# A change to a kernel

A Trainium2 kernel in raw Bass. Each change is traced through the code before it is run; then its result is given, and at the end why.

## The inputs

From the reference program:

~~~python
D_MODEL = 1024
BATCH = 1
SEQ = 128
DEPTH = 2
DEC_BATCH = 1
DEC_SEQ = 256
PAST_LEN = 128
GRID_W = 64
A_WIDTH = D_MODEL // 4
B_WIDTH = D_MODEL // 4
C_WIDTH = D_MODEL // 2
MIX_WIDTH = A_WIDTH + B_WIDTH + C_WIDTH
N_HEADS_ATTN = 8
HEAD_DIM = C_WIDTH // N_HEADS_ATTN
POOL_WINDOWS = (2, 4, 8, 16)
N_POOL_GROUPS = 4
POOL_GROUP_C = B_WIDTH // N_POOL_GROUPS
NA_ROWS_MAX = 8
NA_COLS = 16
NA_QB = NA_COLS
NA_KB = 2 * NA_COLS
PEER_HEADS = 8
PEER_KEYS = 128
PEER_EXPERTS = PEER_KEYS * PEER_KEYS
PEER_TOPK = 16
PEER_QDIM = 256
PEER_HALF = PEER_QDIM // 2
PEER_CHUNK = 128
IN_COLS = 3 * A_WIDTH + B_WIDTH + 3 * C_WIDTH
IN_SPLITS = [A_WIDTH, 2 * A_WIDTH, 3 * A_WIDTH, 3 * A_WIDTH + B_WIDTH,
             3 * A_WIDTH + B_WIDTH + C_WIDTH, 3 * A_WIDTH + B_WIDTH + 2 * C_WIDTH]
N_MOD = 6
EPS = 1e-6
NEG_INF = -1e30
kernel_name = 'hybrid_conv_pool_natten_peer_diffusion_step'
_drawn_inputs = setup_inputs
def setup_inputs(seed: int = 0) -> dict:
    key = jax.random.key(seed)
    ks = jax.random.split(key, 21)
    nrm = jax.random.normal
    f32 = jnp.float32
    D = D_MODEL
    return {
        'x_prompt': nrm(ks[0], (BATCH, SEQ, D), f32),
        'x_sample': nrm(ks[1], (DEC_BATCH, DEC_SEQ, D), f32),
        'c': nrm(ks[2], (DEC_BATCH, D), f32),
        'cache_k': nrm(ks[3], (DEC_BATCH, DEPTH, N_HEADS_ATTN, PAST_LEN, HEAD_DIM), f32),
        'cache_v': nrm(ks[4], (DEC_BATCH, DEPTH, N_HEADS_ATTN, PAST_LEN, HEAD_DIM), f32),
        'c_ctx': nrm(ks[5], (D,), f32),
        'norm1_g': 1.0 + 0.1 * nrm(ks[6], (DEPTH, D), f32),
        'norm2_g': 1.0 + 0.1 * nrm(ks[7], (DEPTH, D), f32),
        'w_ada': nrm(ks[8], (DEPTH, D, N_MOD * D), f32) * (0.5 * D ** -0.5),
        'b_ada': 0.02 * nrm(ks[9], (DEPTH, N_MOD * D), f32),
        'w_in': nrm(ks[10], (DEPTH, D, IN_COLS), f32) * D ** -0.5,
        'conv_w': nrm(ks[11], (DEPTH, 3, A_WIDTH), f32) * 3 ** -0.5,
        'pool_w': nrm(ks[12], (DEPTH, N_POOL_GROUPS, POOL_GROUP_C, POOL_GROUP_C), f32) * POOL_GROUP_C ** -0.5,
        'pool_scale': 1.0 + 0.1 * nrm(ks[13], (DEPTH, B_WIDTH), f32),
        'rpb': 0.1 * nrm(ks[14], (DEPTH, N_HEADS_ATTN, 2 * NA_ROWS_MAX - 1, 2 * NA_COLS - 1), f32),
        'w_out': nrm(ks[15], (DEPTH, MIX_WIDTH, D), f32) * MIX_WIDTH ** -0.5,
        'peer_wq': nrm(ks[16], (DEPTH, D, PEER_HEADS * PEER_QDIM), f32) * D ** -0.5,
        'peer_subkeys': nrm(ks[17], (DEPTH, PEER_HEADS, 2, PEER_KEYS, PEER_HALF), f32) * PEER_HALF ** -0.5,
        'peer_u': nrm(ks[18], (DEPTH, PEER_EXPERTS, D), f32) * D ** -0.5,
        'peer_v': nrm(ks[19], (DEPTH, PEER_EXPERTS, D), f32) * 0.5,
        'final_g': 1.0 + 0.1 * nrm(ks[20], (D,), f32),
    }
def setup_inputs(seed=0):
    import zlib
    import numpy as np
    out = dict(_drawn_inputs(seed))
    spreads = {}
    factors = {'rpb': 7.575}
    for name, (base, spread) in spreads.items():
        noise = np.random.default_rng([zlib.crc32(name.encode()), seed]).standard_normal(out[name].shape)
        drawn = base * np.exp(spread * noise) if base else spread * noise
        out[name] = __import__('jax').numpy.asarray(drawn.astype(out[name].dtype))
    for name, factor in factors.items():
        out[name] = (out[name] * factor).astype(out[name].dtype)
    return out
~~~

## The kernel

This version passes the check below. Parts that the changes do not touch are left out, as marked.

~~~python
from contextlib import ExitStack
import numpy as np
import concourse.bass as bass
from concourse import mybir
F32 = mybir.dt.float32
F32R = mybir.dt.float32r
U32 = mybir.dt.uint32
BF16 = mybir.dt.bfloat16
ALU = mybir.AluOpType
ACT = mybir.ActivationFunctionType
AX = mybir.AxisListType
P = 128
D = 1024
# ... lines 14 to 16 left out
T = TCTX + TLAT
TB = T // P
# ... lines 19 to 22 left out
WCOLS = 256
# ... lines 24 to 30 left out
KEYS = TLAT + 128
PAD = 8
PW = T + 4 * PAD
SEG_AT = (PAD, TCTX + 3 * PAD)
PH, TOPK, NK = 8, 16, 128
HP = 2 * PH
NB = NK
G = 4
# ... lines 39 to 46 left out
MOD_UNIT = 26
# ... lines 48 to 54 left out
WR = 4
# ... lines 56 to 64 left out
TOPK_STEPS, GATE_STEPS = 24, 16
SCATTERED = 1
GT = TB - SCATTERED
NS = 32
NSG = P // NS
TD = T - NS
ORDER = (2, 0, 1)
SCAT_AT = ORDER[0] * P
SLOTS = PH * TOPK // NSG
U_RING, U_GROUP, V_RING = 16, 4, 6
V_PAIRS = V_RING // 2
LEAD_STEPS = (0, 16, 0)
TB_AT = (0, 3, 10)
# ... lines 78 to 83 left out
V_FIRST, V_EVERY, V_AHEAD = 24, 7, 10
LATE_OUT = {0: (), 1: (0,), 2: (1,), 3: (2,), 4: (3, 4)}
NORM_AT = (6, 8, 10, 12)
PIECES = 8
# ... lines 88 to 92 left out
        self.sem = ctx.enter_context(nc.semaphore(name))
        self.per, self.credit = per, credit
    def at(self, l, k):
        return l * self.per + (self.credit + k)
class Chain:
    def __init__(self, eng, sig, base, per):
        self.eng, self.sem, self.base, self.per, self.n = eng, sig.sem, base, per, 0
# ... lines 100 to 107 left out
def build(nc, x_t, c_t, c_rows, vecs_t, w_ada, w_mod, w_in, w_out, w_q, subkeys_t, u_t, v_t, u_rows, v_rows, bias_t, pool_t, ck_t, cv_t, consts,
# ... lines 109 to 111 left out
    def at(name, shape, dtype=F32, offset=None):
        size = (2 if dtype == BF16 else 4) * int(np.prod(shape[1:]))
        if offset is None:
            offset = place[0]
            place[0] += -(-size // 32) * 32
        assert offset + size <= nc.sbuf_usable_end, (name, offset + size)
        return nc.alloc_sbuf_tensor_at(name, list(shape), dtype, offset=offset)
# ... lines 119 to 121 left out
    wring = at("wring", [P, WR, KC, WCOLS])
# ... lines 123 to 188 left out
    g_all = at("g_all", [P, NK, P])
# ... lines 190 to 199 left out
    v_hi = at("v_hi", [P, 4, 512], F32R)
    v_lo = at("v_lo", [P, 4, 512], F32R)
    w_hi = at("w_hi", [P, 2 * G, T], F32R)
    w_lo = at("w_lo", [P, 2 * G, T], F32R)
    w32 = at("w32", [P, 2, T])
    gate2 = at("gate2", [P, 2, G, T])
    act2 = at("act2", [P, 2, G, T], offset=h_at)
    acc_at = place[0]
    acc_s = at("acc_s", [P, D])
# ... lines 209 to 221 left out
    v_rows_s = at("v_rows_s", [P, V_RING, D], offset=split_at)
    place[0] = top_at
    pick_s = at("pick_s", [P, 2, SLOTS])
    w_s = at("w_s", [P, SLOTS])
    ps = ctx.enter_context(nc.psum_tensor([P, 8, 512], F32))
    gate_dram = nc.dram_tensor("gate_scratch", (NK, P, T), F32).ap()
# ... lines 228 to 233 left out
    def S(name, per, credit=0):
        return Signal(nc, ctx, name, per, credit)
# ... lines 236 to 294 left out
    sc_mm = S("sc_mm", 4 * TB)
    sc_evac = S("sc_evac", 4 * TB)
    route_ch = S("route_ch", ROUTE_STEPS * TB)
    gexp_in = S("gexp_in", TB)
    gexp_rdy = S("gexp_rdy", TB)
# ... lines 300 to 302 left out
    NQ = GT * GATE_STEPS
    one_rdy = S("one_rdy", NQ)
    gq_mm = S("gq_mm", NQ, credit=1)
    gq_evac = S("gq_evac", NQ, credit=1)
    ghi_rdy = S("ghi_rdy", GT)
    glw_rdy = S("glw_rdy", GT)
    hot_rdy = S("hot_rdy", NQ)
    two_rdy = S("two_rdy", NQ)
    tq_mm = S("tq_mm", NQ, credit=2)
    half_rdy = S("half_rdy", NQ)
    tq_evac = S("tq_evac", NQ, credit=2)
    g_st = [S(f"g_st{i}", 16 * GT, credit=16) for i in range(PIECES)]
    nought_rdy = S("nought_rdy", 0)
    nought_st = S("nought_st", 16 * PIECES)
    hs_rdy = S("hs_rdy", 1)
    xs_mm = S("xs_mm", 1)
    xs_rdy = S("xs_rdy", 1)
    tok_rdy = S("tok_rdy", 1)
    pick_ld = S("pick_ld", 16 * NSG)
    ur_ld = [S(f"ur_ld{i}", 16 * U_GROUP * (SLOTS // U_RING)) for i in range(U_RING // U_GROUP)]
    dot_rdy = S("dot_rdy", SLOTS)
# ... lines 324 to 330 stand in the diff
    sc_rdy = S("sc_rdy", 1)
    sc_st = S("sc_st", 16 * PH * TOPK)
    uhi_rdy = S("uhi_rdy", NB)
    ulo_rdy = S("ulo_rdy", NB)
    h_mm = S("h_mm", NB, credit=2)
    gelu_rdy = S("gelu_rdy", NB, credit=2)
    act_st = [S(f"act_st{i}", 16 * (NB // AR), credit=16) for i in range(AR)]
    ga_ld = [S(f"ga_ld{i}", 32 * (NG // 2)) for i in range(2)]
    w32_rdy = S("w32_rdy", NB)
    whi_rdy = S("whi_rdy", NB)
    wlo_rdy = S("wlo_rdy", NB)
    NV = 2 * NB
    vhi_rdy = S("vhi_rdy", NV)
    vlo_rdy = S("vlo_rdy", NV, credit=4 * G)
    v_mm = S("v_mm", NV, credit=4)
# ... lines 346 to 356 left out
    mod_sum = S("mod_sum", 0)
# ... lines 358 to 365 left out
    def seg_cols(v):
        return slice(SEGS[v][0], SEGS[v][1])
    def sum_bank(N):
        return 2 if N and N % 2 == 0 else 5
    def ada_tile(slot):
        return wring[:, slot].rearrange("p k n -> p (k n)").rearrange("p (k n) -> p k n", k=KC // 2)
# ... lines 372 to 397 left out
    def output_units(eng, unit_step, looped=True):
        for n in range(4 * G):
            unit_step(0, n, False)
        if looped:
            with eng.Fori(1, NG // 2 - 1) as i:
                for n in range(4 * G):
                    unit_step(i, n, False)
        else:
            for i in range(1, NG // 2 - 1):
                for n in range(4 * G):
                    unit_step(i, n, False)
        for n in range(4 * G):
            unit_step(NG // 2 - 1, n, True)
    @block.sync
    def _(sp):
# ... lines 413 to 420 left out
        for l in range(DEPTH):
            for n in range(W_PER[l]):
# ... lines 423 to 431 left out
                if n < WR:
                    sp.wait_ge(vlo_rdy.sem, vlo_rdy.at(l, G * (n + 1 - WR)))
# ... lines 434 to 436 left out
            def load_u(n, slot):
                sp.dma_start(wring[:, slot].rearrange("p k n -> p (k n)"), u_t[l, n]).then_inc(w_ld[slot].sem, 16)
            def store_gates(tb, piece):
                keys = slice(piece * (NK // PIECES), (piece + 1) * (NK // PIECES))
                sp.dma_start(gate_dram[keys, :, bass.ds(ORDER[tb] * P, P)].rearrange("a b t -> b a t"), g_all[:, keys]) \
                  .then_inc(g_st[piece].sem, 16)
# ... lines 443 to 445 left out
            def store_acts(i, s):
                sp.wait_ge(gelu_rdy.sem, gelu_rdy.at(l, 0) + (i * (2 * WR) + 2 * (s - WR)))
                for b in range(2):
                    p = 2 * ((s + 1) % 2) + b
                    sp.dma_start(act_dram[i * (2 * WR) + (2 * (s - WR - 1) + b), :, 0:TD], act_h[:, p, 0:TD]) \
                      .then_inc(act_st[p].sem, 16)
            def more_u(i, gates_of=None, pieces=(), acts=True):
                for s in range(WR):
# ... lines 454 to 457 left out
                    if s < len(pieces):
                        sp.wait_ge(ulo_rdy.sem, ulo_rdy.at(l, 0) + (i * (2 * WR) + 2 * (s + 1 - WR) + 1))
                        store_gates(gates_of, pieces[s])
            more_u(1, acts=False)
            more_u(2)
            def gates_made(tb):
                sp.wait_ge(gq_evac.sem, gq_evac.at(l, (tb - SCATTERED + 1) * GATE_STEPS))
                sp.sem_inc(sp_passed.sem, 1)
                sp.wait_ge(tq_evac.sem, tq_evac.at(l, (tb - SCATTERED + 1) * GATE_STEPS))
                sp.sem_inc(sp_passed.sem, 1)
            for turn in range(3, NB // 8):
                tb = max((b for b in range(SCATTERED, TB) if GATES_END[b] < turn), default=None)
                pieces = GATE_PIECES.get(turn - GATES_END[tb] - 1, ()) if tb is not None else ()
                if pieces and pieces[0] == 0:
                    gates_made(tb)
                more_u(turn, tb, pieces)
            store_acts(NB // (2 * WR), 0)
            def load_ga(g, buf):
                for dst, src in ((gate2, gate_dram), (act2, act_dram)):
                    sp.dma_start(dst[:, buf, :, 0:TD], src[bass.ds(g * G, G), :, 0:TD].rearrange("b e t -> e b t")) \
                      .then_inc(ga_ld[buf].sem, 16)
            def load_v(g, half, slot):
                sp.dma_start(wring[:, slot].rearrange("p k n -> p (k n)"), v_t[l, g, half]).then_inc(w_ld[slot].sem, 16)
            for n in range(WR + 1):
                if n < WR:
                    sp.wait_ge(ulo_rdy.sem, ulo_rdy.at(l, NB + 2 * (n + 1 - WR)))
# ... lines 484 to 493 stand in the diff
                        sp.sem_inc(sp_passed.sem, 1)
                    for sig in act_st:
                        sp.wait_ge(sig.sem, sig.at(l, 16 * (4 * G // AR)))
                        sp.sem_inc(sp_passed.sem, 1)
                    sp.wait_ge(sc_st.sem, sc_st.at(l, 16 * PH * TOPK))
                    sp.sem_inc(sp_passed.sem, 1)
                    load_ga(0, 0)
                    sp.wait_ge(g_st[2].sem, g_st[2].at(l, 16 * GT))
                    sp.sem_inc(sp_passed.sem, 1)
                    load_ga(1, 1)
            def group_loads(g, n, ga=True):
                if ga:
                    sp.wait_ge(w32_rdy.sem, l * NB + (g - 1) * G)
                    load_ga(g, n)
                for half in range(2):
# ... lines 509 to 516 stand in the diff
                sp.wait_ge(sig.sem, sig.at(l, 16 * GT))
                sp.sem_inc(sp_passed.sem, 1)
            for sig in act_st:
                sp.wait_ge(sig.sem, sig.at(l, 16 * (NB // AR)))
                sp.sem_inc(sp_passed.sem, 1)
            with sp.Fori(2, NG // 2) as i:
                for n in range(2):
                    group_loads(i * 2 + n, n)
        for part_, (done, count, blocks) in enumerate(((yv_rdy, 2, slice(0, 2)), (yv_rdy, 4, slice(2, 4)),
                                                       (yv_rdy, 6, slice(4, 6)), (yp_rdy, 2, slice(6, 8)))):
# ... lines 527 to 530 left out
    def _(pool):
# ... lines 532 to 534 left out
                pool.wait_ge(dot_rdy.sem, dot_rdy.at(l, k - U_RING + 1))
            pool.indirect_dma_start(u_rows_s[:, k % U_RING], None, u_rows,
                                    bass.IndirectOffsetOnAxis(ap=pick_s[:, 0, k:k + 1].bitcast(U32), axis=0)) \
                .then_inc(ur_ld[k % U_RING // U_GROUP].sem, 16)
        def load_rows(l, s):
            if s >= V_RING:
                pool.wait_ge(as_rdy.sem, as_rdy.at(l, s - V_RING + 1))
# ... lines 542 to 554 stand in the diff
            ch = Chain(pool, mod_ch, 0, 3)
            pool.wait_ge(mod_sum.sem, 4 * N_MOD)
            ch.then(nc.gpsimd.tensor_tensor(mods[1][:], mods[1][:],
                                            vec_all[:, 1, 0:6 * KC].unsqueeze(2).to_broadcast([P, 6 * KC, 2]), ALU.add))
            for which, (scale, gain) in enumerate(((SC1, ROW_G1), (SC2, ROW_G2))):
                last = nc.gpsimd.tensor_scalar(gs[1][:, which], mods[1][:, scale:scale + KC], 1.0, None, ALU.add)
            ch.then(last)
            for which, (scale, gain) in enumerate(((SC1, ROW_G1), (SC2, ROW_G2))):
# ... lines 563 to 568 left out
        def squares_added(N):
            pool.wait_ge(sq_rdy.sem, N * KC + 1)
            for k in range(1, KC):
# ... lines 572 to 574 left out
                nc.gpsimd.tensor_tensor(h[:, 0], h[:, 0], h[:, k], ALU.add).then_inc(sa_rdy.sem, 1)
        for l in range(DEPTH):
# ... lines 577 to 601 left out
            for piece in range(PIECES):
                keys = slice(piece * (NK // PIECES), (piece + 1) * (NK // PIECES))
                pool.dma_start(gate_dram[keys, :, SCAT_AT:TD].rearrange("a b t -> b a t"),
                               nought[:, 0:P - NS].unsqueeze(1).to_broadcast([P, NK // PIECES, P - NS])).then_inc(nought_st.sem, 16)
            pool.wait_ge(nought_st.sem, nought_st.at(l, 16 * PIECES))
# ... lines 607 to 610 left out
            nc.gpsimd.tensor_copy(h_s[:].rearrange("p k (g t) -> p k g t", t=NS),
                                  h[:, :, TD:T].unsqueeze(2).to_broadcast([P, KC, NSG, NS])).then_inc(hs_rdy.sem, 1)
            pool.wait_ge(tok_rdy.sem, tok_rdy.at(l, 1))
            pool.sem_inc(pool_passed.sem, 1)
            for g in range(NSG):
                pool.dma_start(pick_s[g * NS:(g + 1) * NS], tok[P - NS:P, :, g * SLOTS:(g + 1) * SLOTS]).then_inc(pick_ld.sem, 16)
            pool.wait_ge(pick_ld.sem, pick_ld.at(l, 16 * NSG))
# ... lines 618 to 622 left out
            for n in range(PH):
                for k in range(TOPK):
                    j = n * TOPK + k
                    if j % 2 == 0 and U_RING + j // 2 < SLOTS:
                        picked_rows(l, U_RING + j // 2)
                    pool.indirect_dma_start(gate_cells, bass.IndirectOffsetOnAxis(ap=scat_i[0:P - NS, j:j + 1], axis=0),
                                            scat_g[0:P - NS, j:j + 1], None, compute_op=ALU.add).then_inc(sc_st.sem, 16)
# ... lines 630 to 632 left out
            pool.wait_ge(h_mm.sem, h_mm.at(l, NB))
            for sig in g_st:
                pool.wait_ge(sig.sem, sig.at(l, 16 * GT))
            pool.sem_inc(pool_passed.sem, 1)
            nc.gpsimd.tensor_tensor(sel[:], ident[:, 0:NS], ident[:, NS:2 * NS], ALU.add).then_inc(sel_rdy.sem, 1)
            for g in range(2, NSG):
                pool.wait_ge(sel_rdy.sem, sel_rdy.at(l, g - 1))
                nc.gpsimd.tensor_tensor(sel[:], sel[:], ident[:, g * NS:(g + 1) * NS], ALU.add).then_inc(sel_rdy.sem, 1)
# ... lines 641 to 647 left out
            for at_ in range(NV):
                n, rest = divmod(at_ - MOD_UNIT, 9)
                if l == 0 and rest == 0 and 2 <= n + 1 < N_MOD:
                    pool.wait_ge(mod_sum.sem, 4 * n)
                    load_mod(n + 1)
                n, rest = divmod(at_ - V_FIRST + V_AHEAD, V_EVERY)
                if rest == 0 and n % 2 == 0 and 0 <= n < SLOTS:
# ... lines 655 to 663 stand in the diff
        for k in range(6, KC):
            nc.gpsimd.tensor_tensor(x[:, k], x[:, k], w32[:, k - 6], ALU.mult).then_inc(yp_rdy.sem, 1)
    @block.tensor
    def _(pe):
        for sig in (gq_mm, tq_mm, h_mm, v_mm):
            pe.sem_inc(sig.sem, sig.credit)
        def sums(N):
# ... lines 671 to 679 left out
        for l in range(DEPTH):
# ... lines 681 to 683 left out
            def tile_in(n):
                pe.wait_ge(w_ld[n % WR].sem, w_ld[n % WR].at(l, 16 * (n // WR + 1)))
                return wring[:, n % WR]
            def modulation(n, t, banks):
                tile_in(n)
                w = ada_tile(n % WR)
                cols, half = divmod(t, 2)
                out = slice((cols % 4) * P, (cols % 4 + 1) * P)
                for k in range(KC // 2):
                    for j in range(4):
                        last = nc.tensor.matmul(ps[32 * j:32 * j + 32, banks[cols // 4], out],
# ... lines 695 to 698 left out
            def modulation_turned(part_, banks):
                pe.wait_ge(ada_evac.sem, ada_evac.at(l, part_ + 1))
                for i, bank in enumerate(banks):
                    for k in range(4):
                        at_ = (4 * i + k) * P
                        last = nc.tensor.transpose(ps[:, bank, k * P:(k + 1) * P], mod_raw[:, at_:at_ + P], ident)
# ... lines 705 to 709 left out
            def columns_split(M):
                pe.wait_ge(cl_rdy.sem, cl_rdy.at(l, M + 1))
# ... lines 712 to 787 left out
            for n in range(NU + 1):
# ... lines 789 to 804 left out
                if n >= 1:
                    m = n - 1
                    head, b, blocks, _ = unit(m)
                    pair = slice((head // 2) * P, (head // 2 + 1) * P)
# ... lines 809 to 852 left out
            for tb in range(TB):
# ... lines 854 to 858 left out
                pe.wait_ge(sc_evac.sem, sc_evac.at(l, 4 * TB))
# ... lines 860 to 863 left out
                for g in range(GATE_STEPS):
# ... lines 865 to 867 left out
                    pe.wait_ge(gq_evac.sem, Q + 1)
# ... lines 869 to 873 left out
                    pe.wait_ge(tq_evac.sem, Q + 1)
# ... lines 875 to 880 left out
            def unit_step(i, n, last_units):
                M = l * NV + (i * (4 * G) + n)
# ... lines 883 to 886 left out
                if last_units and n == 2 * G:
                    pe.wait_ge(sel_rdy.sem, sel_rdy.at(l, NSG - 1))
                    pe.wait_ge(as_rdy.sem, as_rdy.at(l, SLOTS))
# ... lines 890 to 892 left out
                pe.wait_ge(vlo_rdy.sem, M + (len(blocks) + vlo_rdy.credit))
                pe.wait_ge(wlo_rdy.sem, l * NB + (i * (2 * G) + (group * G + blocks[-1] + 1)))
                first = isinstance(i, int) and i == 0
                opening = first and n in (0, G)
                if first and n == G:
                    pe.wait_ge(gelu_rdy.sem, gelu_rdy.at(l, NB))
                for c in range(KC // 2):
                    d = slice(c * P, (c + 1) * P)
                    for of in blocks:
                        for k, (w, v) in enumerate(((w_hi, v_lo), (w_hi, v_hi), (w_lo, v_hi))):
                            cols = slice(0, T if opening and k == 0 else TD)
# ... lines 904 to 908 left out
                last.then_inc(v_mm.sem, len(blocks))
            pe.wait_ge(gq_evac.sem, gq_evac.at(l, NQ))
            pe.wait_ge(tq_evac.sem, tq_evac.at(l, NQ))
# ... lines 912 to 914 left out
        pe.wait_ge(xa_evac.sem, xa_evac.at(DEPTH, TB - KC))
# ... lines 916 to 926 left out
    def _(act):
# ... lines 928 to 942 left out
        def high(l, i, src, pair):
            blocks = slice(2 * pair, 2 * pair + 2)
            nc.scalar.copy(h_hi[:, blocks, 0:T], src[:, blocks]).then_inc(sh_rdy.sem, 1)
        def shift_high(l, which, hi):
            shift = (SH1, SH2)[which]
            nc.scalar.copy(hi[:, :, T:TS], mods[l][:, shift:shift + KC]).then_inc(gh_rdy.sem, 1)
        def scaled_high(l, which, hi, k):
            for v in range(2):
                last = nc.scalar.activation(hi[:, k, seg_cols(v)], x[:, k, seg_cols(v)], ACT.Copy,
                                            scale=gs[l][:, which, k, v:v + 1])
            last.then_inc(gh_rdy.sem, 1)
        def columns_high(l, M):
            n = split_tile(l, M)
            act.wait_ge(w_ld[n % WR].sem, w_ld[n % WR].at(l, 16 * (n // WR + 1)))
            nc.scalar.copy(u_hi[:, M % 2], split_source(l, M)).then_inc(ch_rdy.sem, 1)
        def norm(l, pair):
            k = 2 * pair
            act.wait_ge(xn_rdy.sem, xn_rdy.at(l, pair + 1))
            for v in range(2):
                last = nc.scalar.activation(h[:, k, seg_cols(v)], h[:, k, seg_cols(v)], ACT.Identity,
                                            scale=gs[l][:, 1, k, v:v + 1], bias=mods[l][:, SH2 + k, v:v + 1])
            last.then_inc(h_rdy.sem, 1)
            act.wait_ge(h_rdy.sem, h_rdy.at(l, pair + 1))
            act.wait_ge(hv_rdy.sem, hv_rdy.at(l, pair + 1))
# ... lines 967 to 971 left out
        for l in range(DEPTH):
            act.wait_ge(x_ld.sem, 16)
            if l == 0:
# ... lines 975 to 977 left out
                nc.scalar.copy(mod_raw[:, 0:4 * P], ps[:, 6]).then_inc(ada_evac.sem, 1)
# ... lines 979 to 984 left out
            def project_out(m):
# ... lines 986 to 988 left out
                for v in range(2):
                    cols = seg_cols(v)
# ... lines 991 to 1003 left out
            for m in range(2 * N_IN):
# ... lines 1005 to 1011 left out
                for i in ((m - 17,) if 17 <= m < 19 else (2, 3) if m == 19 else ()):
                    act.wait_ge(vt_mm.sem, vt_mm.at(l, i + 1))
                    nc.scalar.copy(vN[:, :, i * P:(i + 1) * P],
                                   ps[:, 2 + i % 2, 0:T].rearrange("p (b n) -> p b n", b=TB)).then_inc(vt_evac.sem, 1)
            for n in range(NU + 2):
# ... lines 1017 to 1023 left out
                if n < NU:
                    keys = P if unit(n)[1] == 0 else KEYS
# ... lines 1026 to 1034 left out
                if 1 <= n <= NU:
                    m = n - 1
                    cols = unit(m)[2] * P
# ... lines 1038 to 1040 left out
                    nc.scalar.copy(prT[:, m % 2].rearrange("p k q -> p (k q)")[:, 0:cols],
                                   ps[:, 2 + m % 2, 0:cols]).then_inc(t_evac.sem, 1)
# ... lines 1043 to 1101 left out
            def last_gelu(jb):
                act.wait_ge(h_mm.sem, l * NB + (jb * 8 + h_mm.credit))
                act.wait_ge(act_st[AR - 1].sem, act_st[AR - 1].at(l, 0) + (jb * (8 // AR) - 1) * 16)
                nc.scalar.activation(act_h[:, AR - 1, 0:TD], ps[:, 7, 0:TD], ACT.Gelu_apprx_tanh).then_inc(gelu_rdy.sem, 1)
            for tb in range(TB):
                for s in range(LEAD_STEPS[tb] + TOPK_STEPS):
                    hidden_step(TB_AT[tb], s, gelu=s > 0 or 0 < tb <= SCATTERED)
                    if tb == 1 and s == 0:
                        act.wait_ge(tok_rdy.sem, tok_rdy.at(l, 1))
                        act.wait_ge(xs_mm.sem, xs_mm.at(l, 1))
                        nc.scalar.copy(x_s[:], ps[:, 4:6].rearrange("p b n -> p (b n)")).then_inc(xs_rdy.sem, 1)
                    if s == LEAD_STEPS[tb] + EXP_STEP:
                        act.wait_ge(gexp_in.sem, l * TB + tb + 1)
# ... lines 1115 to 1117 left out
                B = l * GT + tb - SCATTERED
                if tb == 1:
                    act.wait_ge(dot_rdy.sem, dot_rdy.at(l, SLOTS))
                    nc.scalar.activation(w_s[:], w_s[:], ACT.Gelu_apprx_tanh).then_inc(sg_rdy.sem, 1)
                act.wait_ge(pk_mm.sem, B + 1)
                nc.scalar.copy(pickT[:].rearrange("p k t -> p (k t)"), ps[:, 2, 0:3 * P]).then_inc(pk_evac.sem, 1)
                nc.scalar.copy(gate_hi[:], ps[:, 2, 2 * P:3 * P]).then_inc(ghi_rdy.sem, 1)
                for sig in g_st:
                    act.wait_ge(sig.sem, sig.at(l, 0) + (tb - SCATTERED) * 16)
                    act.sem_inc(act_passed.sem, 1)
                for g in range(GATE_STEPS):
                    Q = B * GATE_STEPS + g
                    hidden_step(GATES_AT[tb], g)
                    if g == 0:
                        act.wait_ge(glw_rdy.sem, B + 1)
                    act.wait_ge(hot_rdy.sem, Q + 1)
                    for k in range(4):
                        t = 8 * g + 4 + k
                        hot = two_b[g % 2][:, k, 1].bitcast(F32)
                        if k < 2:
                            nc.scalar.activation(two_b[g % 2][:, k, 0], hot, ACT.Copy, scale=gate_hi[:, t:t + 1].bitcast(F32))
                        last = nc.scalar.activation(two_b[g % 2][:, k, 1], hot, ACT.Copy, scale=gate_lo[:, t:t + 1])
                    last.then_inc(two_rdy.sem, 1)
                    act.wait_ge(gq_mm.sem, Q + (1 + gq_mm.credit))
                    nc.scalar.copy(g_all[:, :, 8 * g:8 * g + 4],
# ... lines 1143 to 1161 stand in the diff
            act.wait_ge(sc_st.sem, sc_st.at(l, 16 * PH * TOPK))
# ... lines 1163 to 1188 stand in the diff
                        nc.scalar.activation(c_b[:], c_b[:], ACT.Silu).then_inc(cb_rdy.sem, 1)
                if last_units and l + 1 < DEPTH:
                    if n in (9, 10):
                        columns_high(l + 1, n - 9)
                    if n == 11:
                        mods_wait(act, l + 1, 0)
                        act.wait_ge(as_rdy.sem, as_rdy.at(l, SLOTS))
# ... lines 1196 to 1200 left out
                if last_units and l + 1 == DEPTH and n == 13:
                    root_table()
                    squares(xa_evac, DEPTH, -KC)
            output_units(act, unit_step, looped=False)
# ... lines 1205 to 1207 left out
        for k in range(6, KC):
            last = nc.scalar.activation(w32[:, k - 6], ps[:, TB + 1, 0:T], ACT.Copy, scale=vec_all[:, 0, ROW_FG + k:ROW_FG + k + 1])
        last.then_inc(fb_rdy.sem, 1)
    @block.vector
    def _(dve):
        for sig in (tq_evac, xo_evac, vlo_rdy, xa_evac, pj_mul, pq_mul):
            dve.sem_inc(sig.sem, sig.credit)
        V = nc.vector
        def inverse_root(N, between=None):
# ... lines 1217 to 1219 left out
            V.tensor_scalar(var, ps[:, sum_bank(N), 0:T], 1.0 / D, EPS, ALU.mult, ALU.add).then_inc(var_rdy.sem, 1)
# ... lines 1221 to 1226 left out
            ch.then(V.tensor_scalar(t, t, -0.5, 1.5, ALU.mult, ALU.add))
# ... lines 1228 to 1236 left out
        def gains(l, pair):
            k = 2 * pair + 1
            dve.wait_ge(xn_rdy.sem, xn_rdy.at(l, pair + 1))
# ... lines 1240 to 1254 left out
        def columns_low(l, M):
            dve.wait_ge(ch_rdy.sem, ch_rdy.at(l, M + 1))
# ... lines 1257 to 1264 left out
        def first_added(l, k):
            if k < KC // 2:
                dve.wait_ge(v_mm.sem, v_mm.at(l - 1, NV - G))
            elif k + 1 < KC:
                dve.wait_ge(xa_mm.sem, xa_mm.at(l - 1, k + 1 - KC // 2))
            else:
                dve.wait_ge(v_mm.sem, v_mm.at(l - 1, NV))
# ... lines 1272 to 1275 left out
        def inverse_root_rows():
# ... lines 1277 to 1279 left out
            V.tensor_scalar(var.unsqueeze(2), ps[:, 0:TB, 0:1], 1.0 / D, EPS, ALU.mult, ALU.add).then_inc(var_rdy.sem, 1)
# ... lines 1281 to 1290 left out
        for l in range(DEPTH):
            def modulation(which, banks, scale, gain):
# ... lines 1293 to 1300 left out
                V.scalar_tensor_tensor(gs[0][:, which], mods[0][:, scale:scale + KC], 1.0,
                                       vec_all[:, 0, gain:gain + KC].unsqueeze(2).to_broadcast([P, KC, 2]),
                                       ALU.add, ALU.mult).then_inc(mods_rdy.sem, 1)
            def low(i, src, pair):
                blocks = slice(2 * pair, 2 * pair + 2)
                dve.wait_ge(sh_rdy.sem, sh_rdy.at(l, 4 * i + pair + 1))
# ... lines 1307 to 1373 left out
            for v, (lo, hi) in enumerate(SEGS):
                cols = slice(SEG_AT[v], SEG_AT[v] + hi - lo)
# ... lines 1376 to 1379 left out
            for v, (lo, hi) in enumerate(SEGS):
                cols = slice(SEG_AT[v], SEG_AT[v] + hi - lo)
# ... lines 1382 to 1391 left out
            for n in range(NU + 1):
                if n < NU:
                    head, b, _, _ = unit(n)
                    keys = P if b == 0 else KEYS
# ... lines 1396 to 1409 left out
                if n >= 1:
                    m = n - 1
                    keys = P if unit(m)[1] == 0 else KEYS
# ... lines 1413 to 1435 left out
            for m in range(1, HP):
# ... lines 1437 to 1439 left out
                if m in NORM_AT:
                    pair = NORM_AT.index(m)
# ... lines 1442 to 1463 left out
            for tb in range(TB):
# ... lines 1465 to 1473 left out
                B = l * TB + tb
                ch = Chain(dve, route_ch, B * ROUTE_STEPS, ROUTE_STEPS)
                at_ = TB_AT[tb] + LEAD_STEPS[tb] // 8
# ... lines 1477 to 1569 left out
                dve.wait_ge(gexp_rdy.sem, B + 1)
# ... lines 1571 to 1574 left out
                if tb < SCATTERED:
# ... lines 1576 to 1582 left out
                    V.tensor_scalar(tok[:, 0].bitcast(U32), picked[:, 0], float(l * NB * P), None, ALU.add).then_inc(tok_rdy.sem, 1)
# ... lines 1584 to 1597 left out
                B = l * GT + tb - SCATTERED
                dve.wait_ge(pk_evac.sem, B + 1)
                dve.sem_inc(dve_passed.sem, 1)
                dve.wait_ge(ghi_rdy.sem, B + 1)
                V.tensor_tensor(gate_lo[:], pickT[:, 2], gate_hi[:].bitcast(F32), ALU.subtract).then_inc(glw_rdy.sem, 1)
                def one_hots(Q, g):
                    tokens = slice(8 * g + 4, 8 * g + 8)
# ... lines 1605 to 1614 left out
                def halves_added(Q, g):
                    to = g_all[:, :, 8 * g + 4:8 * g + 8]
                    dve.wait_ge(half_rdy.sem, Q + 1)
                    V.tensor_tensor(to, two_halves(g)[:, 1], to, ALU.add).then_inc(tq_evac.sem, 1)
                if tb == 1:
                    dve.wait_ge(sg_rdy.sem, sg_rdy.at(l, 1))
                    V.tensor_tensor(w_s[:], w_s[:], pick_s[:, 1], ALU.mult).then_inc(ws_rdy.sem, 1)
                one_hots(B * GATE_STEPS, 0)
                for g in range(GATE_STEPS):
                    Q = B * GATE_STEPS + g
# ... lines 1625 to 1633 left out
                        halves_added(Q - 1, g - 1)
                    if g + 1 < GATE_STEPS:
                        one_hots(Q + 1, g + 1)
                    hidden_step(GATES_AT[tb], g)
                halves_added(B * GATE_STEPS + (GATE_STEPS - 1), GATE_STEPS - 1)
            for s in range(NB - 8 - 8 * GATES_END[-1]):
                hidden_step(GATES_END[-1], s)
# ... lines 1641 to 1689 stand in the diff
                            .then_inc(mod_sum.sem, 1)
                if last_units and l + 1 < DEPTH:
                    if n in (10, 11):
                        columns_low(l + 1, n - 10)
                    if n == 11:
                        mods_wait(dve, l + 1, 0)
                        shift_low(l + 1, 0, g1_hi, g1_lo)
                if last_units and n == 13:
                    for k in range(KC):
                        first_added(l + 1, k)
                        if k and l + 1 < DEPTH:
# ... lines 1701 to 1707 stand in the diff
            V.scalar_tensor_tensor(x[:, k], x[:, k], vec_all[:, 0, ROW_FG + k:ROW_FG + k + 1], ps[:, TB, 0:T],
                                   ALU.mult, ALU.mult).then_inc(yv_rdy.sem, 1)
    ctx.close()
def constants():
    out = np.zeros((P, NCONST), np.float32)
    out[:, C_ID:C_ID + P] = np.eye(P)
    out[:, C_ONE:C_ONE + P] = 1.0
# ... lines 1715 to 1728 left out
    row = k // GRID - q // GRID + 7
# ... lines 1730 to 1734 left out
def laid_out(x_prompt, x_sample, c, cache_k, cache_v, c_ctx, norm1_g, norm2_g, w_ada, b_ada, w_in, conv_w, pool_w,
# ... lines 1736 to 1744 left out
    sk = peer_subkeys.reshape(DEPTH, 2, 8, NK, P).transpose(0, 1, 4, 2, 3).reshape(DEPTH, 2, P, -1)
    u_t = peer_u.reshape(DEPTH, NB // 2, 2, P, KC, P).transpose(0, 1, 5, 2, 4, 3).reshape(DEPTH, NB // 2, P, -1)
# ... lines 1747 to 1771 left out
    for name, shape in OUTS:
# ... lines 1773 to 1780 left out
~~~

## The check

Each version is built for the chip and then run in the instruction-level simulator with its race detector on. The run must end, and the outputs must be finite and agree with the reference within bounds. A version can fail by a data race, a semaphore race, a deadlock, NaN or inf, wrong values, a read of memory that it has not written, or a refusal by the build. The simulator fills memory that was never written with NaN and refuses most reads of bytes that still belong to an earlier tile.

## Change 1, to the kernel above

~~~diff
--- before.py
+++ after.py
@@ -324,7 +324,6 @@
     sg_rdy = S("sg_rdy", 1)
     ws_rdy = S("ws_rdy", 1)
     vr_ld = [S(f"vr_ld{i}", 32 * len(range(i, SLOTS // 2, V_PAIRS))) for i in range(V_PAIRS)]
-    vs_rdy = S("vs_rdy", SLOTS)
     sel_rdy = S("sel_rdy", NSG - 1)
     as_rdy = S("as_rdy", SLOTS)
     sc_ch = S("sc_ch", 4)
@@ -484,10 +483,6 @@
                     load_v(n // 2, n % 2, n)
                 if n:
                     store_acts(NB // (2 * WR), n)
-                if n == 0:
-                    gates_made(TB - 1)
-                    for piece in range(3):
-                        store_gates(TB - 1, piece)
                 if n == 1:
                     for sig in g_st[:2]:
                         sp.wait_ge(sig.sem, sig.at(l, 16 * GT))
@@ -509,8 +504,6 @@
                     slot = 2 * n + half
                     sp.wait_ge(vlo_rdy.sem, l * NV + (g * (2 * G) + (G * (half - 3) + vlo_rdy.credit)))
                     load_v(g, half, slot)
-            for piece in range(3, PIECES):
-                store_gates(TB - 1, piece)
             for n in range(2):
                 group_loads(2 + n, n)
             for sig in g_st[3:]:
@@ -542,13 +535,6 @@
             pool.indirect_dma_start(v_rows_s[:, s % V_RING], None, v_rows,
                                     bass.IndirectOffsetOnAxis(ap=pick_s[:, 0, s:s + 1].bitcast(U32), axis=0)) \
                 .then_inc(vr_ld[s // 2 % V_PAIRS].sem, 16)
-        def expert_row(l, s):
-            pool.wait_ge(vs_rdy.sem, vs_rdy.at(l, s + 1))
-            if s == 0:
-                nc.gpsimd.tensor_copy(acc_s[:], v_rows_s[:, 0]).then_inc(as_rdy.sem, 1)
-            else:
-                pool.wait_ge(as_rdy.sem, as_rdy.at(l, s))
-                nc.gpsimd.tensor_tensor(acc_s[:], v_rows_s[:, s % V_RING], acc_s[:], ALU.add).then_inc(as_rdy.sem, 1)
         def load_mod(n):
             pool.dma_start(mod_w[:, n % 2].rearrange("p r k -> p (r k)"), w_mod[n]).then_inc(mod_ld[n % 2].sem, 16)
         def next_modulation():
@@ -655,9 +641,6 @@
                     pool.wait_ge(v_mm.sem, v_mm.at(l, at_))
                     load_rows(l, n)
                     load_rows(l, n + 1)
-                n, rest = divmod(at_ - V_FIRST - 1, V_EVERY)
-                if rest == 0 and 0 <= n < SLOTS:
-                    expert_row(l, n)
             if l == 0:
                 next_modulation()
         pool.wait_ge(fb_rdy.sem, 1)
@@ -1143,19 +1126,26 @@
                                    ps[:, 0].rearrange("p (t i) -> p i t", t=4)).then_inc(gq_evac.sem, 1)
                     act.wait_ge(tq_mm.sem, Q + (1 + tq_mm.credit))
                     nc.scalar.copy(g_all[:, :, 8 * g + 4:8 * g + 8], two_halves(g)[:, 0]).then_inc(half_rdy.sem, 1)
+                if tb + 1 == TB:
+                    act.wait_ge(tq_evac.sem, tq_evac.at(l, NQ))
+                    act.wait_ge(gq_evac.sem, gq_evac.at(l, NQ))
+                    for piece in range(PIECES):
+                        keys = slice(piece * (NK // PIECES), (piece + 1) * (NK // PIECES))
+                        act.dma_start(gate_dram[keys, :, ORDER[tb] * P:(ORDER[tb] + 1) * P].rearrange("a b t -> b a t"), g_all[:, keys]) \
+                            .then_inc(g_st[piece].sem, 16)
                 last_gelu(GATES_END[tb])
             def v_hi_step(i, n, lap=0):
                 M = l * NV + (i * (4 * G) + n)
                 n = n % (4 * G)
                 tile = n // G
                 act.wait_ge(w_ld[tile].sem, (i + (l * FILLS + (W_PER[l] + U_PER) // WR + 1 + lap)) * 16)
-                act.wait_ge(v_mm.sem, M + 1)
-                nc.scalar.copy(v_hi[:, n % 4], wring[:, tile].rearrange("p k n -> p (k n)")
-                               [:, (n % G) * 512:(n % G + 1) * 512]).then_inc(vhi_rdy.sem, 1)
-            def w_hi_step(B, at_, p):
-                act.wait_ge(w32_rdy.sem, l * NB + (B + 1))
+                act.wait_ge(v_mm.sem, M + 2)
+                nc.scalar.copy(v_hi[:, n % 4:n % 4 + 2].rearrange("p a n -> p (a n)"), wring[:, tile].rearrange("p k n -> p (k n)")
+                               [:, (n % G) * 512:(n % G + 2) * 512]).then_inc(vhi_rdy.sem, 2)
+            def w_hi_step(B, at_):
+                act.wait_ge(w32_rdy.sem, l * NB + (B + 2))
                 cols = slice(0, T if isinstance(B, int) and B == 0 else TD)
-                nc.scalar.copy(w_hi[:, at_, cols], w32[:, p, cols]).then_inc(whi_rdy.sem, 1)
+                nc.scalar.copy(w_hi[:, at_:at_ + 2, cols], w32[:, :, cols]).then_inc(whi_rdy.sem, 2)
             plain = NB - 8 - 8 * GATES_END[-1]
             for s in range(plain):
                 hidden_step(GATES_END[-1], s, gelu=s > 0)
@@ -1163,26 +1153,19 @@
             act.sem_inc(act_passed.sem, 1)
             for s in range(8):
                 if s == 7:
-                    w_hi_step(0, 0, 0)
-                    w_hi_step(1, 1, 1)
+                    w_hi_step(0, 0)
                 hidden_step(NB // 8 - 1, s, split=s < 7, gelu=s > 0 or plain > 0)
-                if s in (5, 6):
-                    v_hi_step(0, s - 5)
-            for b in range(2, G):
-                w_hi_step(b, b, b % 2)
+                if s == 6:
+                    v_hi_step(0, 0)
+            w_hi_step(2, 2)
             last_gelu(NB // 8)
             def unit_step(i, n, last_units):
-                if not (last_units and n >= 4 * G - 2):
+                if n % 2 == 0 and not (last_units and n >= 4 * G - 2):
                     v_hi_step(i, n + 2, (n + 2) // (4 * G))
-                if n % 2 == 0 and not (last_units and n >= 2 * G):
+                if n % 4 == 0 and not (last_units and n >= 2 * G):
                     b = n // 2 + G
-                    w_hi_step(i * (2 * G) + b, b % (2 * G), b % 2)
+                    w_hi_step(i * (2 * G) + b, b % (2 * G))
                 at_ = i * (4 * G) + n
-                s, rest = divmod(at_ - V_FIRST, V_EVERY)
-                if rest == 0 and 0 <= s < SLOTS:
-                    b, pair = s % V_RING, vr_ld[s // 2 % V_PAIRS]
-                    act.wait_ge(pair.sem, pair.at(l, 32 * (s // V_RING + 1)))
-                    nc.scalar.activation(v_rows_s[:, b], v_rows_s[:, b], ACT.Copy, scale=w_s[:, s:s + 1]).then_inc(vs_rdy.sem, 1)
                 if l == 0:
                     if at_ == MOD_UNIT - 4:
                         act.wait_ge(cb_ld.sem, 16)
@@ -1641,49 +1624,63 @@
             def v_lo_step(i, n):
                 M = l * NV + (i * (4 * G) + n)
                 n = n % (4 * G)
-                dve.wait_ge(vhi_rdy.sem, M + 1)
-                V.tensor_tensor(v_lo[:, n % 4], wring[:, n // G].rearrange("p k n -> p (k n)")
-                                [:, (n % G) * 512:(n % G + 1) * 512], v_hi[:, n % 4].bitcast(F32),
-                                ALU.subtract).then_inc(vlo_rdy.sem, 1)
-            def w_mult(B, buf, b, p):
-                V.tensor_tensor(w32[:, p, 0:TD], act2[:, buf, b, 0:TD], gate2[:, buf, b, 0:TD], ALU.mult).then_inc(w32_rdy.sem, 1)
-            def w_lo_step(B, at_, p):
-                dve.wait_ge(whi_rdy.sem, l * NB + (B + 1))
-                V.tensor_tensor(w_lo[:, at_, 0:TD], w32[:, p, 0:TD], w_hi[:, at_, 0:TD].bitcast(F32), ALU.subtract) \
-                    .then_inc(wlo_rdy.sem, 1)
+                dve.wait_ge(vhi_rdy.sem, M + 2)
+                V.tensor_tensor(v_lo[:, n % 4:n % 4 + 2].rearrange("p a n -> p (a n)"), wring[:, n // G].rearrange("p k n -> p (k n)")
+                                [:, (n % G) * 512:(n % G + 2) * 512],
+                                v_hi[:, n % 4:n % 4 + 2].rearrange("p a n -> p (a n)").bitcast(F32),
+                                ALU.subtract).then_inc(vlo_rdy.sem, 2)
+            def w_mult(B, buf, b):
+                if B:
+                    dve.wait_ge(wlo_rdy.sem, l * NB + B)
+                V.tensor_tensor(w32[:, :, 0:TD], act2[:, buf, b:b + 2, 0:TD], gate2[:, buf, b:b + 2, 0:TD], ALU.mult).then_inc(w32_rdy.sem, 2)
+            def w_lo_step(B, at_):
+                dve.wait_ge(whi_rdy.sem, l * NB + (B + 2))
+                V.tensor_tensor(w_lo[:, at_:at_ + 2, 0:TD], w32[:, :, 0:TD], w_hi[:, at_:at_ + 2, 0:TD].bitcast(F32), ALU.subtract) \
+                    .then_inc(wlo_rdy.sem, 2)
+            def expert_row(s):
+                b, pair = s % V_RING, vr_ld[s // 2 % V_PAIRS]
+                dve.wait_ge(pair.sem, pair.at(l, 32 * (s // V_RING + 1)))
+                if s == 0:
+                    dve.wait_ge(sel_rdy.sem, sel_rdy.at(l, NSG - 1))
+                    V.tensor_scalar(acc_s[:], v_rows_s[:, b], w_s[:, s:s + 1], None, ALU.mult).then_inc(as_rdy.sem, 1)
+                else:
+                    dve.wait_ge(as_rdy.sem, as_rdy.at(l, s))
+                    V.scalar_tensor_tensor(acc_s[:], v_rows_s[:, b], w_s[:, s:s + 1], acc_s[:], ALU.mult, ALU.add) \
+                        .then_inc(as_rdy.sem, 1)
             for s in range(7):
                 hidden_step(NB // 8 - 1, s)
-                if s in (5, 6):
-                    v_lo_step(0, s - 5)
+                if s == 6:
+                    v_lo_step(0, 0)
             dve.wait_ge(ga_ld[0].sem, ga_ld[0].at(l, 32))
-            V.memset(w32[:, 0, TD:T], 0.0)
+            V.memset(w32[:, :, TD:T], 0.0)
             for b in range(0, G, 2):
-                if b:
-                    dve.wait_ge(wlo_rdy.sem, wlo_rdy.at(l, b))
-                w_mult(b, 0, b, 0)
-                w_mult(b + 1, 0, b + 1, 1)
-                w_lo_step(b, b, 0)
-                w_lo_step(b + 1, b + 1, 1)
+                w_mult(b, 0, b)
+                w_lo_step(b, b)
             dve.wait_ge(wlo_rdy.sem, wlo_rdy.at(l, G))
             dve.sem_inc(dve_passed.sem, 1)
             def unit_step(i, n, last_units):
-                next_w = n % 2 == 0 and not (last_units and n >= 2 * G)
+                next_w = n % 4 == 0 and not (last_units and n >= 2 * G)
                 b = n // 2 + G
                 B = i * (2 * G) + b
                 if next_w:
                     buf = (b // G) % 2
                     if b % G == 0:
                         dve.wait_ge(ga_ld[buf].sem, (l * (NG // 2) + (i + (b // (2 * G) + 1))) * 32)
-                    w_mult(B, buf, b % G, b % 2)
-                if not (last_units and n >= 4 * G - 2):
+                    w_mult(B, buf, b % G)
+                if n % 2 == 0 and not (last_units and n >= 4 * G - 2):
                     v_lo_step(i, n + 2)
                 if next_w:
-                    w_lo_step(B, b % (2 * G), b % 2)
+                    w_lo_step(B, b % (2 * G))
+                s, rest = divmod(i * (4 * G) + n - V_FIRST, V_EVERY)
+                if rest == 0 and 0 <= s < SLOTS:
+                    expert_row(s)
                 if l == 0:
                     m = MOD_AT.get(i * (4 * G) + n)
                     if m is not None:
                         if m == 0:
                             dve.wait_ge(cb_rdy.sem, 1)
+                        else:
+                            dve.wait_ge(mod_sum.sem, m)
                         dve.wait_ge(mod_ld[m // 4 % 2].sem, 16 * (m // 8 + 1))
                         V.tensor_tensor_reduce(mod_p[:], mod_w[:, m // 4 % 2, m // 2 % 2], c_b[:, m % 2], 1.0, 0.0,
                                                ALU.mult, ALU.add, mods[1][:, m // 2, m % 2:m % 2 + 1]) \
@@ -1701,7 +1698,7 @@
                             first_low(l + 1, k - 1)
                     if l + 1 < DEPTH:
                         first_low(l + 1, KC - 1)
-            output_units(dve, unit_step, looped=l > 0)
+            output_units(dve, unit_step, looped=False)
         inverse_root_rows()
         dve.wait_ge(fb_mm.sem, 1)
         for k in range(6):
~~~

### Trace

**Step 1. Hunks in order.**
- 324: semaphore `vs_rdy` is removed.
- 484, 509: SP no longer runs `gates_made(TB - 1)` or `store_gates(TB - 1, 0..7)`. This touches `g_st`, `gate_dram`, `g_all` and `sp_passed`.
- 542, 655: GpSimd loses `expert_row` (`acc_s`, `as_rdy`, `v_rows_s`).
- 1143: ACT stores the last block's gates after waits on `tq_evac` and `gq_evac`. `v_hi_step` and `w_hi_step` handle two slots and increment by 2.
- 1163: the ACT call sites are paired, and the scaling of `v_rows_s` is removed.
- 1641: `v_lo_step`, `w_mult` and `w_lo_step` are paired. `expert_row` moves to DVE, the memset covers both halves of `w32`, and a `mod_sum` wait is added.
- 1701: the DVE units are unrolled.

Constants: NB = 128, G = 4, NV = 256, SLOTS = 128 // 4 = 32, TB = 3, GT = 2, TD = 352, NQ = 32.

**Step 2. Gate stores on ACT.** Block tb = 2 goes to columns `ORDER[2] * P` = 128..255, the same as before.
- `g_all` is written by the ACT copies (`gq_evac`) and by DVE `halves_added` (`tq_evac`, after `half_rdy`). Both are waited at `at(l, NQ)`, which equals the old `(2 - 1 + 1) * 16` = 32.
- Each `g_st[piece]` still receives 32 per layer.
- Could the tb = 1 store and the tb = 2 store be in flight together on one semaphore? ACT waits `sig.at(l, 0) + (tb - SCATTERED) * 16` on every `g_st` before tb = 2 starts. That value is credit plus 16, the completed tb = 1 store, so they cannot.
- SP still waits `16 * GT` on `g_st[:2]`, `g_st[2]` and `g_st[3:]` before loading gates. Group 2 needs keys 8..11, which lie in piece 0 of 16 keys.
- The removed SP waits on `gq_evac` and `tq_evac` guarded only these stores. No wait on `sp_passed` is printed.

**Step 3. Paired `v_hi` and `v_lo`.** Call arguments are n = 0 and then n + 2 with n even, so `n % 4` and `n % G` are 0 or 2. The slices are 0:2 or 2:4, 1024 columns of a 2048-column `wring` slot, and both units of a pair share one tile.
- Do the slots get overwritten early? With `v_mm` credit 4, raw M + 2 means M − 2 units are finished, which is units up to M − 3. Slots for M and M + 1 last held M − 4 and M − 3, so both are free.
- The layer base has the same form as before: `per` is NV and the credit is added once.
- PE increments by `len(blocks)` per matmul batch, and its definition is left out. With single units, ACT at unit 0 calls M = 2 and waits 4, the credit. At M = 4 it waits 6, which needs units 0 and 1, produced in the prologue. With batches of two the values are also even and reached.
- A batch of four could not have passed the old wait M + 1 at M = 5 with the slots in use. The counts are therefore reachable.
- `v_lo_step` waits `vhi_rdy` M + 2, so it follows ACT's wait on `v_mm`.
- The last call is i = 15, n = 12, giving M = 254 and units 254 and 255. The totals stay at 256.
- SP waits on `vlo_rdy` at multiples of G plus a credit of 16, all even values.

**Step 4. Paired `w32`, `w_hi`, `w_lo`.** n = 0, 4, 8, 12 give b = 4, 6, 8, 10, so B = 8i + 4, 6, 8, 10 and at_ = 4, 6, 0, 2. With the prologue's 0 and 2, every even B is covered. In the last trip n = 0 and 4 give 124 and 126, so the total is 128.
- `w_mult(B)` waits `wlo_rdy` at l·128 + B, which is the previous pair's `w_lo_step`. That step waited `whi_rdy`, so both readers of `w32` are finished.
- `if B:` needs an integer, and `looped=False` supplies one.
- Is `w_hi` overwritten while PE reads it? Take n = 8, where blocks 8 and 9 go into slots 0 and 1. Group 0 is read by units 0..7.
- ACT's preceding `v_hi_step(i, 10)` waits raw 12, which is 8 units finished. That covers all of group 0, and the wait comes earlier on ACT's queue.
- At n = 0 of trip 1, slots 4 and 5 need units 8..15. There M = 18, the wait is 20, and 16 units are finished, which is sufficient.
- `w_lo_step` inherits this order through `whi_rdy`.

**Step 5. The memset.** `w_hi_step(0, 0)` now copies columns 0:384 of both `w32` halves, and `V.memset(w32[:, :, TD:T], 0.0)` writes columns 352:384 of both.
- The memset carries no increment. ACT waits `w32_rdy` 2, raised by the next DVE instruction.
- The Trainium skill, "PSUM — Partial Sum Buffer", states that the VectorE queue is strict FIFO, so the later instruction's completion increment covers the memset.
- Could an earlier reader of `w32[:, 1, TD:T]` still be active? In layer 1 the previous reader is layer 0's first ACT copy, which is ordered by the `whi_rdy` waits long before.
- Which earlier uses in the same layer share those bytes cannot be read from the printed lines.

**Step 6. `ga_ld` buffers.** For n = 0, b = 4 gives buf 1 with wait (i + 1)·32. For n = 8, b = 8 gives buf 0 with wait (i + 2)·32. Both are unchanged. SP reloads after `w32_rdy` ≥ (g − 1)·4, a value the steps of 2 hit exactly.

**Step 7. `expert_row` on DVE.** Row s runs at unit 24 + 7s, and s = 31 runs at unit 241, before PE's wait on `as_rdy` 32 at unit 248.
- Loads for rows n and n + 1 go out at at_ = 14 + 7n, after `v_mm` reaches at_.
- For n = 6, at_ = 56 and `load_rows(7)` waits `as_rdy` 2. Row 1 runs at unit 31, so there is no cycle. For n = 30, at_ = 224 needs row 25, run at unit 199.
- DVE at unit 24 needs the loads at unit 14, which need only earlier units.
- The pair wait 32·(s // 6 + 1) covers both DMAs. The next fill of that pair waits `as_rdy` for row s − 6 and row s − 5 separately. By `as_rdy` alone, row 6 could therefore load and increment pair 0 after row 0 is done, while row 1's wait on 32 is outstanding.
- Is that a semaphore race? Row 0's instruction followed a wait on the same value 32, and the load follows `as_rdy` 1. The value was already passed in order, which closes the question.
- `acc_s` is chained by `as_rdy`.
- The first write waits `sel_rdy` at NSG − 1. GpSimd raises that after its waits on `h_mm` and `g_st`, so DVE inherits what GpSimd knew, including anything sharing the bytes at `acc_at`. The last stores behind `g_st`, those of tb = 2, are issued by ACT before the units, so no cycle forms.
- `w_s` is last written by DVE at tb = 1 (`ws_rdy`) and is now read by DVE as a pointer scalar. The Trainium skill, "VectorE: DVE Perf Modes", warns of stale same-engine reads and says an intervening operation removes them.
- A semaphore chain from `ws_rdy` is not printed explicitly. However, the later `tq_evac` increments lead through ACT's store, `g_st` and `sel_rdy` back to DVE's wait.
- All operands are fp32 in SBUF and start at partition 0.

**Step 8. `mod_sum` wait.** The m-th reduce waits for m earlier increments, all from DVE in layer 0. This orders the writes to `mod_p` and is reachable if m rises in order. `MOD_AT` is left out.

**Step 9. Weighing.** No count mismatch, cycle or uncovered overwrite was found. The riskiest new access is DVE's read of `w_s` and its first write of `acc_s`, which `dve.wait_ge(sel_rdy.sem, sel_rdy.at(l, NSG - 1))` closes. Next is the paired `w_hi` overwrite, closed by `act.wait_ge(v_mm.sem, M + 2)`. Remaining risk lies in unprinted lines. The forecast is a pass.

Verdict before the run: it passes the check (chance of passing: 66 in 100).

### Result

The version passed the check. It also gave the right result on a Trainium2 chip.

## Why change 1 passed

A near version failed with a data race:

~~~text
RaceCondition: Single-core race (core 0)
WRITE(mod_p_127) without proper synchronization with prior op WRITE(mod_p_127) which is DVE instruction #1254, but this WRITE is only synchronized with DVE instructions through #1251.
Prior Instruction I-22222 : DVE TENSOR_TENSOR_REDUCE wait:S[mod_ld0]>=16 out=[dt.float32@mod_p_127_set:[[1024, 128], [1, 1024]], dt.float32@mods_next_58_set+1:[[96, 128], [1, 1]]] in=[dt.float32@mod_w_126_set:[[4096, 128], [1, 1024]], dt.float32@c_b_125_set+1024:[[2048, 128], [1, 1024]], 0, 1] isa_opcode=174 verify=True op_name=TENSOR_TENSOR_REDUCE rd1_en=True subdim=0 shape=CustomDveShape.TTSS imm2=0.0 row=1 perf_max=0 stateful=False 
[cut]
~~~

From that version to this one:

~~~diff
--- before.py
+++ after.py
@@ -1680,4 +1680,6 @@
                         if m == 0:
                             dve.wait_ge(cb_rdy.sem, 1)
+                        else:
+                            dve.wait_ge(mod_sum.sem, m)
                         dve.wait_ge(mod_ld[m // 4 % 2].sem, 16 * (m // 8 + 1))
                         V.tensor_tensor_reduce(mod_p[:], mod_w[:, m // 4 % 2, m // 2 % 2], c_b[:, m % 2], 1.0, 0.0,
~~~

The place most exposed was the run of `V.tensor_tensor_reduce(mod_p[:], ...)` in layer 0: every trip writes the same `mod_p`. The near version lacked `dve.wait_ge(mod_sum.sem, m)` and was refused: two DVE writes of `mod_p`, the later synchronized only "through #1251" while the prior is #1254. The deciding rule comes from the message: queue order on DVE does not order two writes; a wait or an explicit drain must. The Trainium skill, "VectorE: DVE Perf Modes", measures only same-engine read-after-write, so the message is stricter.

The passing kernel has the same reduce without that wait. There `w_mult` ran in every even unit, ACT's `w_hi_step` waited on its `w32_rdy`, and `w_lo_step` in the same unit waited on `whi_rdy`. A reduce in an even unit was thus ordered after all DVE work before that unit's `w_mult`, the reduces of earlier units included. Pairing leaves this chain in every fourth unit only (`n % 4 == 0`). The chain over `v_mm` is no nearer: in both versions it reaches back, at the wait on `vhi_rdy` in unit u, only to about unit u − 4. Reduces two units apart therefore likely lost their order. The message fits this: after a `w_mult` at #1251 come `v_lo_step`, `w_lo_step` and then a reduce at #1254, if only such instructions are counted. `MOD_AT` is not printed, so the spacing is unconfirmed.

The added wait names the previous reduce directly: each reduce does `.then_inc(mod_sum.sem, 1)`, so value m means reduce m − 1 has completed. The near version on a chip: not run.

The trace in hindsight. Right outcome; the main risk was under-ranked. Step 8 decided it ("This orders the writes to `mod_p`") without asking what ordered them before; step 9 ranked other accesses higher. The pass settles that m rises in order.

Step 5's reason goes further than its page, which gives queue order only, but its conclusion holds: the message's "through #1251" counts a waited increment as covering the earlier instructions of that engine, and the run accepted the memset. What queue order does not replace is the wait itself.

Step 7, "Row 0's instruction followed a wait", closes only row 6's load; row 7's waits `as_rdy` 2, after row 1.

Step 3's remark that a batch of four "could not have passed the old wait" is false: units 0..3 fill the four slots and raise `v_mm` to 8, past the 6 that M = 5 waits for. The new waits are met by such a batch too, so its conclusion stands.

Steps 3 (`blocks`), 7 (`acc_at` sharing) and 8 (`MOD_AT`) rested on left-out lines.

To carry over. When steps on one engine other than TensorE are paired or thinned, list the repeated writes to one scratch buffer between them (here `mod_p`) and recount which wait or explicit drain still orders each write after the last; the race detector does not accept queue order for that.
